# A change to a kernel

A Trainium2 kernel in Tile for eight cores. Each change is traced through the code before it is run; then its result is given, and at the end why.

## The inputs

From the reference program:

~~~python
D_MODEL = 1024
BATCH = 1
SEQ = 256
DEPTH = 1
HEAD_DIM = 64
NSA_KV_GROUPS = 2
NSA_HEADS = (D_MODEL // 2) // HEAD_DIM
NSA_HPG = NSA_HEADS // NSA_KV_GROUPS
NSA_WIDTH = NSA_HEADS * HEAD_DIM
NSA_BRANCHES = 3
CMP_BLOCK = 32
CMP_STRIDE = 16
CMP_HIDDEN = 256
SEL_BLOCK = 64
SEL_TOPN = 16
WINDOW = 512
DIFF_QK_DIM = 64
DIFF_V_DIM = 2 * DIFF_QK_DIM
DIFF_HEADS = (D_MODEL - NSA_WIDTH) // DIFF_V_DIM
DIFF_WIDTH = DIFF_HEADS * DIFF_V_DIM
MIX_WIDTH = NSA_WIDTH + DIFF_WIDTH
N_ATTN_HEADS = NSA_HEADS + DIFF_HEADS
OFF_NSA_KV = NSA_WIDTH
OFF_NSA_GATE = OFF_NSA_KV + NSA_BRANCHES * 2 * NSA_KV_GROUPS * HEAD_DIM
OFF_DIFF_Q = OFF_NSA_GATE + NSA_HEADS * NSA_BRANCHES
OFF_DIFF_K = OFF_DIFF_Q + DIFF_HEADS * 2 * DIFF_QK_DIM
OFF_DIFF_V = OFF_DIFF_K + DIFF_HEADS * 2 * DIFF_QK_DIM
IN_COLS = OFF_DIFF_V + DIFF_WIDTH
REL_BUCKETS = 32
REL_MAX_DIST = 128
PEER_HEADS = 8
PEER_NKEYS = 128
PEER_EXPERTS = PEER_NKEYS ** 2
PEER_TOPK = 16
PEER_QDIM = 256
QBLOCK = 128
def setup_float32(seed: int = 0) -> dict:
    key = jax.random.key(0)
    ks = jax.random.split(key, 22)
    f32 = jnp.float32
    L, D = DEPTH, D_MODEL
    def nrm(k, shape, sd):
        return sd * jax.random.normal(k, shape, f32)
    return {
        'x': nrm(ks[0], (BATCH, SEQ, D), 1.0),
        'c': nrm(ks[1], (BATCH, D), 1.0),
        'rel_bias': nrm(ks[2], (REL_BUCKETS, N_ATTN_HEADS), 0.5),
        'ada_w': nrm(ks[3], (L, D, 6 * D), 0.5 * D ** -0.5),
        'ada_b': nrm(ks[4], (L, 6 * D), 0.02),
        'norm1_g': 1.0 + nrm(ks[5], (L, D), 0.02),
        'norm2_g': 1.0 + nrm(ks[6], (L, D), 0.02),
        'w_in': nrm(ks[7], (L, D, IN_COLS), D ** -0.5),
        'w_out': nrm(ks[8], (L, MIX_WIDTH, D), MIX_WIDTH ** -0.5),
        'cmp_pos': nrm(ks[9], (L, 2, CMP_BLOCK, HEAD_DIM), 0.02),
        'cmp_w1': nrm(ks[10], (L, 2, CMP_BLOCK * HEAD_DIM, CMP_HIDDEN), (CMP_BLOCK * HEAD_DIM) ** -0.5),
        'cmp_w2': nrm(ks[11], (L, 2, CMP_HIDDEN, HEAD_DIM), CMP_HIDDEN ** -0.5),
        'lam_q1': nrm(ks[12], (L, DIFF_QK_DIM), 0.1),
        'lam_k1': nrm(ks[13], (L, DIFF_QK_DIM), 0.1),
        'lam_q2': nrm(ks[14], (L, DIFF_QK_DIM), 0.1),
        'lam_k2': nrm(ks[15], (L, DIFF_QK_DIM), 0.1),
        'diff_subln_g': 1.0 + nrm(ks[16], (L, DIFF_V_DIM), 0.02),
        'peer_wq': nrm(ks[17], (L, D, PEER_HEADS * PEER_QDIM), D ** -0.5),
        'peer_sub_keys': nrm(ks[18], (L, 2, PEER_NKEYS, PEER_QDIM // 2), (PEER_QDIM // 2) ** -0.5),
        'peer_u': nrm(ks[19], (L, PEER_EXPERTS, D), D ** -0.5),
        'peer_v': nrm(ks[20], (L, PEER_EXPERTS, D), 1.0),
        'final_g': 1.0 + nrm(ks[21], (D,), 0.02),
    }
def setup_float32(seed=0):
    import zlib
    import numpy as np
    out = dict(_drawn_inputs(seed))
    spreads = {}
    factors = {'norm1_g': 4.566,
     'cmp_pos': 22.009,
     'lam_q1': 2.972,
     'lam_q2': 21.916,
     'diff_subln_g': 19.554,
     'final_g': 7.544,
     'norm2_g': 3.745}
    for name, (base, spread) in spreads.items():
        noise = np.random.default_rng([zlib.crc32(name.encode()), seed]).standard_normal(out[name].shape)
        drawn = base * np.exp(spread * noise) if base else spread * noise
        out[name] = __import__('jax').numpy.asarray(drawn.astype(out[name].dtype))
    for name, factor in factors.items():
        out[name] = (out[name] * factor).astype(out[name].dtype)
    return out
def setup_inputs():
    return {k: jnp.asarray(v).astype(jnp.bfloat16) for k, v in setup_float32(0).items()}
~~~

## The kernel

This version passes the check below. Parts that the changes do not touch are left out, as marked.

~~~python
import math
import ml_dtypes
import numpy as np
import concourse.bass as bass
from concourse import mybir
A = mybir.AluOpType
F = mybir.ActivationFunctionType
X = mybir.AxisListType.X
BF = mybir.dt.bfloat16
F32 = mybir.dt.float32
I32 = mybir.dt.int32
CORES = ("core_a", "core_b", "hbm")
NEG = -1e30
def input_shard_spec():
    return {
        "c": (None, CORES),
        "ada_w": (None, CORES, None),
        "peer_u": (None, CORES, None),
        "peer_v": (None, CORES, None),
    }
def _consts():
    c = np.zeros((128, 128 * 4 + 2 + 512), np.float32)
# ... lines 23 to 35 left out
def _codes():
    t = [(a << 4) | b for a in range(2) for b in range(16)]
    t += [(a << 4) | b for a in (2, 3) for b in range(5)]
    t += [(a << 4) | b for a in range(4, 16) for b in range(3)]
    row = np.concatenate([np.arange(128), np.arange(128), np.array(t)]).astype(np.int32)
    return np.broadcast_to(row, (128, row.size)).copy()
LAM_INIT = 0.8 - 0.6 * math.exp(-0.3 * 0)
def kernel(tc, ins, outs):
    with tc.manual_schedule():
        _body(tc, ins, outs[0])
def _body(tc, ins, out):
    nc = tc.nc
    V, S, G, T, SY = nc.vector, nc.scalar, nc.gpsimd, nc.tensor, nc.sync
    mm = T.matmul
    cst = nc.inline_tensor(_consts(), name="cst")
    cstu = nc.inline_tensor(_codes(), name="cstu")
    gate = nc.dram_tensor("gate", [16, 1], F32)
    gateb = nc.dram_tensor("gateb", [16, 1], BF)
    dd = nc.dram_tensor("dtoep", [12, 512], BF)
    with tc.sbuf_pool(name="sb", bufs=1) as sb, tc.psum_pool(name="pa", bufs=4) as pa, tc.psum_pool(
        name="pb", bufs=2
    ) as pb, tc.psum_pool(name="pt", bufs=2) as ptp, tc.sbuf_pool(name="unp", bufs=2) as unp:
        def st(shape, dt, name, tag=None):
            return sb.tile(shape, dt, name=name, tag=tag or name)
        def PA(shape=(128, 512), dt=F32):
            return pa.tile(list(shape), dt, name="pa")
        def PB(shape=(128, 512), dt=F32):
            return pb.tile(list(shape), dt, name="pb")
        def PT(shape=(128, 1024), dt=BF):
            return ptp.tile(list(shape), dt, name="pt")
        cs = st([128, 514 + 512], BF, "cs")
        ccol = st([128, 1], BF, "ccol")
        xn = st([128, 2, 1024], BF, "xn", "xn")
# ... lines 69 to 71 left out
        S.dma_start(out=cs[:, 0:514], in_=cst[:, 0:514])
        SY.dma_start(out=ccol[:], in_=ins["c"].rearrange("o p -> p o"))
        xv = ins["x"].rearrange("o (j p) d -> p (o j) d", p=128)
        SY.dma_start(out=xn[:, 0], in_=xv[:, 0])
        SY.dma_start(out=ada1[:], in_=ins["ada_w"][0, :, 0:2048])
        SY.dma_start(out=xn[:, 1], in_=xv[:, 1])
        S.preload_act_table_set("natural_log_exp_and_others")
        S.dma_start(out=relx[0:32, :], in_=ins["rel_bias"][:, :])
        S.dma_start(out=cs[:, 514:1026], in_=cst[:, 514:1026])
        pid = SY.partition_id()
        pidG = G.partition_id()
        pidS = S.partition_id()
        ident, anti, iota, ones, vld, Eoh = (
            cs[:, 0:128], cs[:, 128:256], cs[:, 256:384], cs[:, 384:512], cs[:, 512:513], cs[:, 514:1026],
        )
# ... lines 87 to 92 left out
        W = ins["w_in"].rearrange("o (k p) n -> p (o k) n", p=128)
        wa = st([128, 8, 963], BF, "wa", "wa")
# ... lines 95 to 97 left out
        def load_w(dst, n, src):
            SY.dma_start(out=wa[:, :, dst : dst + n], in_=W[:, :, bass.ds(src, n)])
        w1 = st([128, 16, 64], BF, "w1")
        posr = st([16, 128], BF, "posr")
        ada2 = st([128, 4096], BF, "ada2")
        w2 = st([64, 2, 4, 64], BF, "w2")
        xo = st([32, 1024], BF, "xo")
        woN = st([128, 4, 1024], BF, "woN")
        woD = st([128, 4, 1024], BF, "woD")
        wq = st([128, 8, 256], BF, "wq")
        skr = st([128, 2, 128], BF, "skr")
        codes = st([128, 256 + 78], I32, "codes")
        vv = st([128, 16, 1024], BF, "vv")
        U = ins["peer_u"].rearrange("o (n p) d -> p (o n) d", p=128)
        Vd = ins["peer_v"].rearrange("o (n p) d -> p (o n) d", p=128)
        ngate = iter(range(16))
        def hold(ap):
            i = next(ngate)
            SY.dma_start(out=(gate if ap.dtype == F32 else gateb)[i : i + 1, :], in_=ap)
        mod1 = st([128, 8, 16], F32, "mod1")
        mod2 = st([128, 8, 32], F32, "mod2")
        hidA = st([64, 8, 30], BF, "hidA")
        rN = st([128, 8, 32], BF, "rN")
        rD = st([128, 8, 16], BF, "rD")
        H = st([128, 8, 8, 32], BF, "H")
        RT = [st([128, 3, 16], BF, f"RT{j}") for j in range(2)]
        GR = [st([128, 8, 256], BF, f"GR{j}") for j in range(2)]
        rR = [st([128, 8, 128], BF, f"rR{j}") for j in range(2)]
        fin = [st([128, 8, 128], BF, f"fin{j}") for j in range(2)]
        allb = [mod1, mod2, hidA, rN, rD, H, *RT, *GR, *rR, *fin]
        with tc.collective(replica_groups=[list(range(8))], shared_outs=[b[:] for b in allb], sems=len(allb)) as cc:
            sem = iter(cc.sems)
            def xchg(dst, src, **kw):
                s = next(sem)
                n = cc.remote_dma_broadcast_einops(dst, src, remote_sem=s, **kw)
                cc.wait_inc(s, n, acquire=[dst])
# ... lines 134 to 141 left out
            V.reciprocal(ce[:], ce[:])
            sil = st([128, 2], BF, "sil")
            V.tensor_mul(cf[:], ce[:], cf[:])
            V.tensor_copy(sil[:, 0:1], cf[:])
            V.tensor_sub(sil[:, 1:2], cf[:], sil[:, 0:1])
            ss = st([128, 2], F32, "ss")
            junk = st([128, 128], BF, "junk")
            hT = st([128, 8, 256], BF, "hT")
            rstd1 = st([128, 2], F32, "rstd1")
            XP = [PA() for _ in range(4)]
            def rsqrt(dst, src, tmp, scale):
                S.activation(tmp, src, F.Ln, scale=scale, bias=epst[:, 0:1])
                S.activation(dst, tmp, F.Exp, scale=-0.5)
            def xp(k):
                return XP[k // 2][:, (k % 2) * 256 : (k % 2) * 256 + 256]
            def x_half(j):
                S.activation(hT[:, 4 * j : 4 * j + 4].rearrange("p a b -> p (a b)"), xn[:, j], F.Square, accum_out=ss[:, j : j + 1])
                rsqrt(rstd1[:, j : j + 1], ss[:, j : j + 1], ss[:, j : j + 1], 1.0 / 1024)
                dhi = st([128, 128], BF, f"dhi{j}")
                dlo = st([128, 128], BF, f"dlo{j}")
                V.tensor_scalar_mul(dhi[:], ident, rstd1[:, j : j + 1])
                V.scalar_tensor_tensor(out=dlo[:], in0=ident, scalar=rstd1[:, j : j + 1], in1=dhi[:], op0=A.mult, op1=A.subtract)
                return dhi, dlo
            def x_mm(j, d, ks=range(8)):
                for k in ks:
                    for i in range(2):
                        mm(xp(k)[:, j * 128 : (j + 1) * 128], lhsT=xn[:, j, k * 128 : (k + 1) * 128], rhs=d[i][:], start=(i == 0), stop=(i == 1))
            wt = ptp.tile([128, 512], F32, name="pt")
            def warm(n):
                for _ in range(n):
                    mm(wt[:], lhsT=ident, rhs=cs[:, 0:512], start=True, stop=True)
            warm(5)
            d0 = x_half(0)
            x_mm(0, d0, range(4))
            pm = PB()
            for n in range(16):
                mm(pm[:, 2 * n : 2 * n + 2], lhsT=ada1[:, n * 128 : (n + 1) * 128], rhs=sil[:], start=True, stop=True)
            pd = PB()
            mm(pd[0:12, :], lhsT=relx[:], rhs=Eoh[0:33, :], start=True, stop=True)
            dsb = st([12, 512], BF, "dsb")
            m1s = st([128, 16], F32, "m1s")
            V.reduce_sum(m1s[:], pm[:, 0:32].rearrange("p (j h) -> p j h", h=2), axis=X)
            xchg(mod1[:], m1s[:], repeat="R p f -> S p R f")
            x_mm(0, d0, range(4, 8))
            d1 = x_half(1)
            V.tensor_copy(dsb[:], pd[0:12, :])
            G.dma_start(out=dd[:, :], in_=dsb[:])
            bN = st([128, 256], BF, "bN")
            base = dd[bass.ds(pidG, 1), 0:16]
            G.dma_start(out=bN[:], in_=bass.AP(dd, base.offset, [[1, 128], [1, 256]]))
            bD = st([128, 256], BF, "bD")
            base = dd[bass.ds(pidG // 2 + 8, 1), bass.ds((1 - pidG % 2) * 16, 16)]
            G.dma_start(out=bD[:], in_=bass.AP(dd, base.offset, [[32, 8], [1, 16], [1, 256]]))
            lamq = st([128, 4, 64], BF, "lamq")
            for i, n in enumerate(("lam_q1", "lam_k1", "lam_q2", "lam_k2")):
                G.dma_start(out=lamq[:, i, :], in_=ins[n][0, :].partition_broadcast(128))
            pv = PT()
            T.transpose(pv[:, 0:73], vrow[0:73, :], ident[0:73, 0:73])
            vt = st([128, 73], F32, "vt")
            V.tensor_copy(vt[:], pv[:, 0:73])
# ... lines 202 to 206 left out
            x_mm(1, d1)
            warm(4)
            load_w(0, 128, 512 + par * 128)
            hold(m1s[0:1, 0:1])
            SY.dma_start(out=posr[:], in_=ins["cmp_pos"].rearrange("o v (a b) d -> (o v) a (b d)", b=2)[bass.ds(par, 1)].rearrange("v a f -> (v a) f"))
            load_w(128, 64, 768 + g64)
            load_w(192, 64, 1024 + g64)
            SY.dma_start(
                out=w1[:],
                in_=ins["cmp_w1"].rearrange("o v (a p) h -> p (o v) a h", p=128)[:, bass.ds(par, 1), :, bass.ds((pid // 2) * 64, 64)].rearrange("p v a h -> p (v a) h"),
            )
            load_w(256, 64, pid * 64)
            load_w(579, 128, 1816 + d128)
            load_w(707, 128, 1304 + d128)
            load_w(576, 3, 1280 + pid * 3)
            load_w(320, 64, 896 + g64)
            load_w(384, 64, 1152 + g64)
# ... lines 224 to 240 left out
            def xf_(*ks):
                for k in ks:
                    S.activation(xf[:, k], xp(k), F.Identity, scale=a1[:, k : k + 1], bias=shA[:, k : k + 1])
                    if k % 2 == 0:
                        G.tensor_tensor(out=hL[:, k], in0=xf[:, k], in1=hT[:, k], op=A.subtract)
            def proj(c0, n=128, pool=PA, more=False):
                p = pool()
                for k in range(8):
                    mm(p[0:n, 0:256], lhsT=wa[:, k, c0 : c0 + n], rhs=hT[:, k], start=(k == 0), stop=(k == 7 and not more))
                return p
            def proj_lo(p, c0):
                for k in (0, 2, 4, 6, 1, 3, 5, 7):
                    mm(p[:, 0:256], lhsT=wa[:, k, c0 : c0 + 128], rhs=hL[:, k], start=False, stop=(k == 7))
            tok = st([128, 2, 256], BF, "tok")
            p = proj(0, pool=PB)
            S.copy(tok[0:64, 0, :], p[0:64, 0:256])
            V.tensor_copy(tok[64:128, 0, 0:255], p[0:64, 1:256])
            S.copy(tok[0:64, 1, :], p[64:128, 0:256])
            V.tensor_copy(tok[64:128, 1, 0:255], p[64:128, 1:256])
            p = proj(128, pool=PB)
            kT = st([128, 256], BF, "kT")
            S.copy(kT[:], p[:, 0:256])
            xf_(0, 1, 2, 3, 4, 5, 6, 7)
            pp_ = PT()
            T.transpose(pp_[:, 0:16], posr[:], ident[0:16, 0:16])
            posT = st([128, 16], BF, "posT")
            V.tensor_copy(posT[:], pp_[:, 0:16])
            ph = PB()
            for a in range(16):
                mm(ph[0:64, 0:30], lhsT=w1[:, a], rhs=tok[:, :, 2 * a : 2 * a + 225 : 16], start=(a == 0), stop=(a == 15))
            for a in range(16):
                mm(ph[0:64, 32:33], lhsT=w1[:, a], rhs=posT[:, a : a + 1], start=(a == 0), stop=(a == 15))
            p = proj(256, 64, pool=PB)
            qT = st([128, 256], BF, "qT")
            for k in (1, 3):
# ... lines 276 to 282 left out
            V.tensor_scalar(out=hu[:], in0=hu[:], scalar1=0.044715, scalar2=1.0, op0=A.mult, op1=A.add)
            V.tensor_mul(hu[:], hu[:], hx[:])
            V.tensor_scalar_max(hu[:], hu[:], -50.0)
            S.activation(hu[:], hu[:], F.Exp, scale=-2.0 * math.sqrt(2.0 / math.pi))
            V.tensor_scalar_add(hu[:], hu[:], 1.0)
            V.reciprocal(hu[:], hu[:])
            hid = st([64, 30], BF, "hid")
            V.tensor_mul(hid[:], hu[:], hx[:])
            xchg(hidA[:], hid[:], repeat="R p f -> S p R f")
            S.mul(qT[0:64, :], p[0:64, 0:256], 0.125)
            S.mul(qT[64:128, :], p[0:64, 0:256], 0.125)
            pdk = proj(579, 128, PB, True)
            hold(hu[0:1, 0:1])
            un0 = st([128, 2, 1024], BF, "un0", "xn")
            SY.dma_start(out=un0[:], in_=U[:, 0:2])
            SY.dma_start(out=ada2[:], in_=ins["ada_w"][0, :, 2048:6144])
            SY.dma_start(out=xo[:], in_=ins["x"][0, bass.ds(pid * 32, 32), :])
            SY.dma_start(out=woN[:], in_=ins["w_out"][0, 0:512].rearrange("(h p) n -> p h n", p=128))
            SY.dma_start(out=woD[:], in_=ins["w_out"][0, 512:1024].rearrange("(h p) n -> p h n", p=128))
            def maxes(segs, name):
                nm = st([128, len(segs)], F32, name + "m")
                for i, (ap, w) in enumerate(segs):
                    V.tensor_reduce(out=nm[:, i : i + 1], in_=ap, axis=X, op=A.max, negate=True)
                return nm
            def exps(segs, nm, name):
                sm = st([128, len(segs)], F32, name + "s")
                P = []
                for i, (ap, w) in enumerate(segs):
                    pt = st([128, w], BF, f"{name}p{i}")
                    S.activation(pt[:], ap, F.Exp, bias=nm[:, i : i + 1], accum_out=sm[:, i : i + 1])
                    P.append(pt)
                V.reciprocal(sm[:], sm[:])
                return P, sm
            def diag(scal, name):
                d = st([128, 128], BF, name)
                V.tensor_scalar_mul(d[:], ident, scal)
                return d
            def nsa_logits(j):
                w = 128 * (j + 1)
                L = [PA(), PA()]
                for b in range(2):
                    mm(L[b][:, 0:w], lhsT=anti, rhs=bN[:, 128 - 128 * j : 256], start=True, stop=False)
                    mm(L[b][:, 0:w], lhsT=qT[b * 64 : (b + 1) * 64, j * 128 : (j + 1) * 128], rhs=kT[b * 64 : (b + 1) * 64, 0:w], start=False, stop=True)
                return [(L[b][:, 0:w], w) for b in range(2)]
            def nsa_coef(j, sm):
                c = st([128, 2], F32, f"cf{j}")
                V.tensor_mul(c[:], sm[:], gt[:, j, 1:3])
                return [diag(c[:, i : i + 1], f"dn{j}{i}") for i in range(2)]
            def nsa_pt(j, P, dgn):
                pp = PA()
                for b in range(2):
                    for s in range(j + 1):
                        c = b * (j + 1) + s
                        mm(pp[:, c * 128 : (c + 1) * 128], lhsT=P[b][:, s * 128 : (s + 1) * 128], rhs=dgn[b][:], start=True, stop=True)
                pT_ = st([128, 256 * (j + 1)], BF, f"pT{j}")
                S.copy(pT_[:], pp[:, 0 : 256 * (j + 1)])
                return pT_
            def nsa_o(j, pT_):
                for b in range(2):
                    for s in range(j + 1):
                        c = b * (j + 1) + s
                        mm(pN[:, j * 128 : (j + 1) * 128], lhsT=vn[:, s, b * 128 : (b + 1) * 128], rhs=pT_[:, c * 128 : (c + 1) * 128], start=(c == 0), stop=False)
            uT = st([128, 16, 8, 128], BF, "uT")
            un1 = unp.tile([128, 2, 1024], BF, name="un")
            un = [un0[:], un1[:]]
            def u_t(e):
                pu = PT()
                for k in range(8):
                    T.transpose(pu[:, k * 128 : (k + 1) * 128], un[e // 2][:, e % 2, k * 128 : (k + 1) * 128], ident)
                return pu
            def u_e(e, pu, eng):
                dst = uT[:, e].rearrange("p k t -> p (k t)")
                if eng is V:
                    V.tensor_copy(dst, pu[:])
                else:
                    S.copy(dst, pu[:])
            def u_pair(i, ev=None):
                p0, p1 = u_t(2 * i), u_t(2 * i + 1)
                u_e(2 * i, p0, ev or V)
                u_e(2 * i + 1, p1, S)
# ... lines 363 to 387 left out
            kc = st([64, 15], BF, "kc")
            S.copy(kc[:], pk[0:64, bass.ds((pidS // 4) * 15, 15)])
            vc = st([15, 128], BF, "vc")
            for u in range(2):
                S.copy(vc[:, u * 64 : (u + 1) * 64], pk[0:15, bass.ds((pidS // 4) * 64 + 64, 64)])
            lp = st([128, 2, 64], F32, "lp")
            V.tensor_mul(lp[:], lamq[:, 0::2, :], lamq[:, 1::2, :])
            ls = st([128, 2], F32, "ls")
            V.reduce_sum(ls[:], lp[:], axis=X)
            S.activation(ls[:], ls[:], F.Exp)
            nlam = st([128, 1], F32, "nlam")
            V.tensor_sub(nlam[:], ls[:, 1:2], ls[:, 0:1])
            V.tensor_scalar_add(nlam[:], nlam[:], -LAM_INIT)
            LD = [PA(), PA()]
            for m in range(2):
                mm(LD[m][:, 0:256], lhsT=anti, rhs=bD[:], start=True, stop=False)
            for m in range(2):
                mm(LD[m][:, 0:256], lhsT=dqT[m * 64 : (m + 1) * 64].rearrange("p s i -> p (s i)"), rhs=dkT[m * 64 : (m + 1) * 64, :], start=False, stop=True)
            sd = [(LD[m][:, 0:256], 256) for m in range(2)]
            md_ = maxes(sd, "dif")
# ... lines 408 to 410 left out
            for j in range(2):
                p = PA()
                for k in range(8):
                    mm(p[:, 0:259], lhsT=hT[:, k, j * 128 : (j + 1) * 128], rhs=wa[:, k, 320:579], start=(k == 0), stop=(k == 7))
                pvs.append(p)
            PD, smd = exps(sd, md_, "dif")
            V.tensor_mul(smd[:, 1:2], smd[:, 1:2], nlam[:])
            dg = [diag(smd[:, m : m + 1], f"dg{m}") for m in range(2)]
            Lc = PA()
            for j in range(2):
                nb = 7 + 8 * j
                mm(Lc[:, j * 16 : j * 16 + nb], lhsT=anti, rhs=bN[:, 159 - 128 * j : 256 : 16], start=True, stop=False)
                mm(Lc[:, j * 16 : j * 16 + nb], lhsT=qT[0:64, j * 128 : (j + 1) * 128], rhs=kc[:, 0:nb], start=False, stop=True)
            pq = PA()
            for s in range(2):
                for m in range(2):
                    mm(pq[:, s * 128 : (s + 1) * 128], lhsT=PD[m][:, s * 128 : (s + 1) * 128], rhs=dg[m][:], start=(m == 0), stop=(m == 1))
            for j in range(2):
                p = pvs[j]
                V.tensor_scalar_max(gt[:, j], p[:, 256:259], -80.0)
                S.copy(vn[:, j, 256:384], p[:, 128:256])
            S.activation(gt[:], gt[:], F.Exp, scale=-1.0)
            sc = [(Lc[:, j * 16 : j * 16 + 7 + 8 * j], 7 + 8 * j) for j in range(2)]
            pdT = st([128, 256], BF, "pdT")
            V.tensor_copy(pdT[:], pq[:, 0:256])
            mc = maxes(sc, "cm")
            V.tensor_scalar_add(gt[:], gt[:], 1.0)
            V.reciprocal(gt[:], gt[:])
            V.tensor_mul(gt[:, 0, 0:1], gt[:, 0, 0:1], vld)
            pN = PB()
            dg1 = nsa_coef(1, sm1)
            Pc, smc = exps(sc, mc, "cm")
            po = PA()
            for s in range(2):
                mm(po[:, 0:128], lhsT=pdT[:, s * 128 : (s + 1) * 128], rhs=vn[:, s, 256:384], start=(s == 0), stop=(s == 1))
            so = st([128, 1], F32, "so")
            S.activation(junk[:], po[:, 0:128], F.Square, accum_out=so[:])
            rsqrt(so[:], so[:], so[:], 1.0 / 128)
            od = st([128, 128], BF, "od")
            V.tensor_copy(od[:], po[:, 0:128])
            dg0 = nsa_coef(0, sm0)
            dgo = diag(so[:, 0:1], "dgo")
            for j in (0, 1):
                p = pvs[j]
                V.tensor_copy(
                    vn[:, j, 0:256].rearrange("p (b u d) -> p b u d", b=2, u=2),
                    p[:, 0:128].rearrange("p (b d) -> p b d", b=2).unsqueeze(2).to_broadcast([128, 2, 2, 64]),
                )
            pT1 = nsa_pt(1, P1, dg1)
            pz = PA()
            mm(pz[:, 0:128], lhsT=od[:], rhs=dgo[:], start=True, stop=True)
            sD = st([128, 8, 16], BF, "sD")
            V.tensor_scalar_mul(sD[:], pz[:, 0:128].rearrange("p (s i) -> p s i", s=8), subg[:, 0:1])
            xchg(rD[:], sD[:], rearrange="R p S t -> S p R t")
            pT0 = nsa_pt(0, P0, dg0)
            V.tensor_mul(smc[:], smc[:], gt[:, :, 0])
            dgc = [diag(smc[:, j : j + 1], f"dgc{j}") for j in range(2)]
            nsa_o(1, pT1)
            pc_ = PB()
            for j in range(2):
                nb = 7 + 8 * j
                mm(pc_[0:nb, j * 128 : (j + 1) * 128], lhsT=Pc[j][:, 0:nb], rhs=dgc[j][:], start=True, stop=True)
            pTc = st([15, 256], BF, "pTc")
            V.tensor_copy(pTc[0:7, 0:128], pc_[0:7, 0:128])
            V.tensor_copy(pTc[:, 128:256], pc_[0:15, 128:256])
            mm(pN[:, 128:256], lhsT=vc[:, :], rhs=pTc[:, 128:256], start=False, stop=True)
            nsa_o(0, pT0)
            mm(pN[:, 0:128], lhsT=vc[0:7, :], rhs=pTc[0:7, 0:128], start=False, stop=True)
            sN = st([128, 8, 32], BF, "sN")
            S.copy(sN[:].rearrange("p s t -> p (s t)"), pN[:, 0:256])
            xchg(rN[:], sN[:], rearrange="R p S t -> S p R t")
            pm2 = PB()
            for n in range(32):
                mm(pm2[:, 2 * n : 2 * n + 2], lhsT=ada2[:, n * 128 : (n + 1) * 128], rhs=sil[:], start=True, stop=True)
            m2s = st([128, 32], F32, "m2s")
            V.reduce_sum(m2s[:], pm2[:, 0:64].rearrange("p (j h) -> p j h", h=2), axis=X)
            xchg(mod2[:], m2s[:], repeat="R p f -> S p R f")
            pxo = PT()
            for k in range(8):
                T.transpose(pxo[:, k * 32 : (k + 1) * 32], xo[:, k * 128 : (k + 1) * 128], ident[0:32, 0:32])
            xoT = st([128, 8, 32], F32, "xoT")
            V.tensor_copy(xoT[:].rearrange("p k t -> p (k t)"), pxo[:, 0:256])
            u_pair(0)
            def bk(ap, n=32):
                return ap.unsqueeze(2).to_broadcast([128, 8, n])
            def bt(ap, n=32):
                return ap.unsqueeze(1).to_broadcast([128, 8, n])
            unw = st([128, 4, 2, 1024], BF, "unw", "wa")
            un += [unw[:, i] for i in range(4)]
            for i in range(1, 4):
                SY.dma_start(out=un[i], in_=U[:, 2 * i : 2 * i + 2])
            hold(rN[0:1, 0, 0:1])
            SY.dma_start(out=wq[:], in_=ins["peer_wq"].rearrange("o (k p) n -> p (o k) n", p=128)[:, :, bass.ds(pid * 256, 256)])
            SY.dma_start(out=skr[:], in_=ins["peer_sub_keys"].rearrange("o v k d -> k (o v) d"))
            SY.dma_start(out=codes[:], in_=cstu[:, :])
            for i in range(4, 6):
                SY.dma_start(out=un[i], in_=U[:, 2 * i : 2 * i + 2])
            iotaR = st([128, 128, 16], BF, "iotaR", "hT")
            G.tensor_copy(iotaR[:], iota.unsqueeze(2).to_broadcast([128, 128, 16]))
            psk = PT()
            skT = st([128, 2, 128], BF, "skT")
            for p_ in range(2):
                T.transpose(psk[:, p_ * 128 : (p_ + 1) * 128], skr[:, p_], ident)
            V.tensor_copy(skT[:].rearrange("p a b -> p (a b)"), psk[:, 0:256])
            un6 = unp.tile([128, 2, 1024], BF, name="un")
            un7 = st([128, 2, 1024], BF, "un7", "xn")
            un += [un6[:], un7[:]]
            for i in range(6, 8):
                SY.dma_start(out=un[i], in_=U[:, 2 * i : 2 * i + 2])
            rN2 = st([128, 4, 32], BF, "rN2")
            V.tensor_copy(rN2[0:64], rN[0:64, 0::2, :])
            V.tensor_copy(rN2[64:128], rN[64:128, 1::2, :])
            md = st([128, 32], F32, "md")
            V.reduce_sum(md[:], mod2[:].rearrange("p r f -> p f r"), axis=X)
            V.tensor_add(md[:], md[:], bT[:, 16:48])
            gA, shF, gF = md[:, 0:8], md[:, 8:16], md[:, 24:32]
            a2 = st([128, 8], F32, "a2")
            V.tensor_scalar_add(a2[:], md[:, 16:24], 1.0)
            V.tensor_mul(a2[:], a2[:], vt[:, 56:64])
            pw = PB()
            for c in range(8):
                d = pw[:, c * 32 : (c + 1) * 32]
                for h in range(4):
                    mm(d, lhsT=woN[:, h, c * 128 : (c + 1) * 128], rhs=rN2[:, h], start=(h == 0), stop=False)
                for h in range(4):
                    mm(d, lhsT=woD[:, h, c * 128 : (c + 1) * 128], rhs=rD[:, 2 * h : 2 * h + 2].rearrange("p a b -> p (a b)"), start=False, stop=(h == 3))
            u_e(2, u_t(2), S)
            x1 = st([128, 8, 32], F32, "x1")
            V.tensor_mul(x1[:], pw[:, 0:256].rearrange("p (k t) -> p k t", k=8), bk(gA))
            V.tensor_add(x1[:], x1[:], xoT[:])
            def colnorm(xx, name, n):
                sq = st([128, 8, n], BF, name + "q")
                V.tensor_mul(sq[:], xx, xx)
                pn = PB()
                for k in range(8):
                    mm(pn[:, 0:n], lhsT=ones, rhs=sq[:, k], start=(k == 0), stop=(k == 7))
                r = st([128, n], F32, name + "r")
                rsqrt(r[:], pn[:, 0:n], r[:], 1.0 / 1024)
                return r
            r2 = colnorm(x1[:], "n2", 32)
            h2 = st([128, 8, 32], F32, "h2")
            V.tensor_mul(h2[:], x1[:], bk(a2[:]))
            pu3 = u_t(3)
            V.tensor_mul(h2[:], h2[:], bt(r2[:]))
            hs = st([128, 8, 32], BF, "hs")
            V.tensor_add(hs[:], h2[:], bk(shF))
            xchg(H[:], hs[:], repeat="R p k t -> S p R k t")
            u_e(3, pu3, V)
            u_pair(2)
            u_pair(3)
            hold(H[0:1, 7, 7, 31:32])
            for i in range(4):
                SY.dma_start(out=vv[:, 2 * i : 2 * i + 2], in_=Vd[:, 2 * i : 2 * i + 2])
            qp = st([128, 2, 2, 8, 16], BF, "qp")
            for p_ in range(2):
                pq_ = PB()
                for k in range(8):
                    mm(pq_[:, 0:256], lhsT=wq[:, k, p_ * 128 : (p_ + 1) * 128], rhs=H[:, :, k, :], start=(k == 0), stop=(k == 7))
                V.tensor_copy(qp[:, p_].rearrange("p j r i -> p r j i"), pq_[:, 0:256].rearrange("p (r j i) -> p r j i", r=8, j=2))
            act = st([128, 16, 256], BF, "act", "ada2")
            def umm(e2):
                p = PA()
                for i in range(2):
                    for k in range(8):
                        mm(p[:, i * 256 : (i + 1) * 256], lhsT=uT[:, 2 * e2 + i, k], rhs=H[:, :, k, :], start=(k == 0), stop=(k == 7))
                return p
            def gelu(e2, p):
                S.activation(act[:, 2 * e2 : 2 * e2 + 2].rearrange("p a t -> p (a t)"), p[:], F.Gelu_apprx_tanh)
            def uphase(e2):
                gelu(e2, umm(e2))
            iota16 = iota[:, 0:16]
            psb = []
            for j in range(2):
                p = PB()
                for p_ in range(2):
                    mm(p[:, p_ * 128 : (p_ + 1) * 128], lhsT=qp[:, p_, j].rearrange("p r i -> p (r i)"), rhs=skT[:, p_], start=True, stop=True)
                psb.append(p)
            zs = []
            rts_ = []
            def topk(j):
                v16 = st([128, 2, 16], F32, f"v16{j}")
                w_ = st([128, 2, 128], F32, f"w_{j}", ("ada1", "w1")[j])
                w2_ = st([128, 2, 128], F32, f"w2_{j}", ("w2", "xo")[j])
                yield
                V.scalar_tensor_tensor(out=w_[:].rearrange("p a b -> p (a b)").bitcast(I32), in0=psb[j][:, 0:256].bitcast(I32), scalar=-128, in1=codes[:, 0:256], op0=A.bitwise_and, op1=A.bitwise_or)
                for p_ in range(2):
                    yield
                    V.max(out=v16[:, p_, 0:8], in_=w_[:, p_])
                for p_ in range(2):
                    yield
                    V.match_replace(out=w2_[:, p_], in_to_replace=v16[:, p_, 0:8], in_values=w_[:, p_], imm_value=-3e38)
                for p_ in range(2):
                    yield
                    V.max(out=v16[:, p_, 8:16], in_=w2_[:, p_])
                cand = st([128, 78], F32, f"cand{j}")
                for o, a0, na, nb in ((0, 0, 2, 16), (32, 2, 2, 5), (42, 4, 12, 3)):
# ... lines 607 to 613 left out
                yield
                V.scalar_tensor_tensor(out=cand[:].bitcast(I32), in0=cand[:].bitcast(I32), scalar=-256, in1=codes[:, 256:334], op0=A.bitwise_and, op1=A.bitwise_or)
                cw = st([128, 78], F32, f"cw{j}")
                best = st([128, 16], F32, f"best{j}")
# ... lines 618 to 639 left out
                rt = st([128, 3, 16], BF, f"rt{j}")
                zs.append(z)
                oh = st([128, 2, 16, 16], BF, f"oh{j}")
                yield
# ... lines 644 to 647 left out
                with nc.allow_low_precision("small exact integers"):
                    V.reduce_sum(rt[:, 0:2], oh[:], axis=X)
                yield
                V.reciprocal(z[:], z[:])
                yield
                V.tensor_scalar_mul(rt[:, 2], be[:], z[:, 0:1])
                rts_.append(rt)
            def run(*gens):
                live = list(gens)
                while live:
                    for g in list(live):
                        try:
                            next(g)
                        except StopIteration:
                            live.remove(g)
            def steps(g, n):
                for _ in range(n):
                    next(g)
            def send_rt(j, rt):
                prt = PT()
                for q in range(3):
                    T.transpose(prt[0:16, q * 128 : (q + 1) * 128], rt[:, q], ident)
                rts = st([16, 3, 8, 16], BF, f"rts{j}")
                V.tensor_copy(rts[:].rearrange("k q s i -> k (q s i)"), prt[0:16, 0:384])
                xchg(RT[j][:], rts[:], rearrange="R k q S i -> S (R k) q i")
            late = st([128, 2, 2, 2048], BF, "late", "wa")
            wv = late[:, 0].rearrange("p j (e r i) -> p j e r i", e=16, r=8)
            o1 = late[:, 1, 0].rearrange("p (c t) -> p c t", t=16)
            o2 = late[:, 1, 1].rearrange("p (c t) -> p c t", t=16)
            GS = [st([128, 8, 16, 16], BF, f"GS{j}", ("woN", "hL")[j]) for j in range(2)]
            def onehots(j):
                def b(q):
                    return RT[j][:, q, :].unsqueeze(1).to_broadcast([128, 128, 16])
                V.tensor_tensor(out=o2, in0=iotaR[:], in1=b(1), op=A.is_equal)
                V.tensor_tensor(out=o1, in0=iotaR[:], in1=b(0), op=A.is_equal)
                V.tensor_tensor(out=o1, in0=o1, in1=b(2), op=A.mult)
            def gates_mm(j, g0=0, g1=4):
                for i4 in range(g0, g1):
                    pg = PB()
                    for i in range(4):
                        t = i4 * 4 + i
                        mm(pg[:, i * 128 : (i + 1) * 128], lhsT=o2[:, :, t], rhs=o1[:, :, t], start=True, stop=True)
                    S.copy(GS[j][:].rearrange("p s e t -> p t (s e)")[:, i4 * 4 : i4 * 4 + 4, :], pg[:].rearrange("p (t c) -> p t c", t=4))
                if g1 == 4:
                    xchg(GR[j][:], GS[j][:].rearrange("p s e t -> p s (e t)"), rearrange="R p S f -> S p R f")
            def load_v(lo, hi, ap):
                hold(ap)
                for i in range(lo, hi):
                    SY.dma_start(out=vv[:, 2 * i : 2 * i + 2], in_=Vd[:, 2 * i : 2 * i + 2])
            t0, t1 = topk(0), topk(1)
            p0, p1 = umm(0), umm(1)
            n = 8
            steps(t0, 8)
            while not rts_:
                next(t0, None)
                next(t1, None)
                n += 1
                if n == 17:
                    u_pair(4, S)
            p2 = umm(2)
            send_rt(0, rts_[0])
            run(t1)
            p3 = umm(3)
            S.preload_act_table_set("gelu_apprx_tanh_and_others")
            gelu(0, p0)
            gelu(1, p1)
            send_rt(1, rts_[1])
            gelu(2, p2)
            gelu(3, p3)
            u_pair(5, S)
            load_v(4, 6, RT[1][0:1, 0, 0:1])
            uphase(4)
            onehots(0)
            u_pair(6, S)
            gates_mm(0, 0, 2)
            u_pair(7, S)
            gates_mm(0, 2, 4)
            uphase(5)
            load_v(6, 8, GR[0][0:1, 0, 0:1])
            onehots(1)
            uphase(6)
            gates_mm(1, 0, 2)
            uphase(7)
            gates_mm(1, 2, 4)
            acv = act[:].rearrange("p e (r j i) -> p e r j i", r=8, j=2)
            sR = [st([128, 8, 8, 16], BF, f"sR{j}", ("woN", "woD")[j]) for j in range(2)]
            def weigh(j):
                gr = GR[j][:].rearrange("p r (e i) -> p e r i", e=16)
                for e in range(0, 16, 4):
                    V.tensor_mul(wv[:, j, e : e + 4], acv[:, e : e + 4, :, j, :], gr[:, e : e + 4])
            def vphase(j, mid=()):
# ... lines 739 to 745 left out
                for h in range(2):
# ... lines 747 to 749 left out
                    )
                xchg(rR[j][:], sR[j][:].rearrange("p s d t -> p s (d t)"), rearrange="R p S f -> S p R f")
            def final(j):
                pf = PB()
                for r in range(8):
                    mm(pf[:, 0:128], lhsT=ident, rhs=rR[j][:, r], start=(r == 0), stop=(r == 7))
                y = st([128, 8, 16], F32, f"y{j}")
                V.tensor_mul(y[:], pf[:, 0:128].rearrange("p (k t) -> p k t", k=8), bk(gF, 16))
# ... lines 758 to 763 left out
                yield
                py = PT()
                T.transpose(py[:, 0:128], yb[:].rearrange("p i k -> p (i k)"), ident)
                fs = st([128, 128], BF, f"fs{j}")
                V.tensor_copy(fs[:], py[:, 0:128])
                xchg(fin[j][:], fs[:], repeat="R p f -> S p R f")
                ov = out.rearrange("o (r j i) (k c) -> (o j) (i k) r c", r=8, j=2, k=8)
                for h in range(2):
                    (SY, S)[h].dma_start(out=ov[j][:, 4 * h : 4 * h + 4], in_=fin[j][:, 4 * h : 4 * h + 4])
            weigh(0)
            S.preload_act_table_set("natural_log_exp_and_others")
# ... lines 775 to 780 left out
~~~

## The check

Each version is built for the chip and then run in the instruction-level simulator with its race detector on. The run must end, and the outputs must be finite and agree with the reference within bounds. A version can fail by a data race, a semaphore race, a deadlock, NaN or inf, wrong values, a read of memory that it has not written, or a refusal by the build. The simulator fills memory that was never written with NaN and refuses most reads of bytes that still belong to an earlier tile. Tile gives a tile its slot at its first write; tiles of one tag take their slots in the order in which the code first writes them, while other ready work may be reordered; a deadlock over slots is found when the kernel is built. The race detector takes semaphore waits and drains, with what follows from them, as order. Queue order serves between TensorE's matmuls and transposes, except in the row-tile case below; on another engine it does not order a compute instruction's write after an earlier compute instruction's read, whatever the distance. It also counts as data races, when nothing orders them, two engines on one PSUM bank and 32-partition quadrant, reads included; two matmuls from different row tiles of one tiling mode into one bank and quadrant; and two Pool instructions in which different Q7 cores both read or both write the same 16 partitions, the cores being counted from each operand's start partition. A wait on an engine's compute instruction covers its earlier compute instructions. Most reads of SBUF or PSUM bytes last written under another tensor's name are refused, padding included.

## Change 1, to the kernel above

~~~diff
--- before.py
+++ after.py
@@ -166,10 +166,10 @@
                 for k in ks:
                     for i in range(2):
                         mm(xp(k)[:, j * 128 : (j + 1) * 128], lhsT=xn[:, j, k * 128 : (k + 1) * 128], rhs=d[i][:], start=(i == 0), stop=(i == 1))
-            wt = ptp.tile([128, 512], F32, name="pt")
-            def warm(n):
+            def warm(n, w=512):
+                wt = PT((128, 512), F32)
                 for _ in range(n):
-                    mm(wt[:], lhsT=ident, rhs=cs[:, 0:512], start=True, stop=True)
+                    mm(wt[:, 0:w], lhsT=ident, rhs=cs[:, 0:w], start=True, stop=True)
             warm(5)
             d0 = x_half(0)
             x_mm(0, d0, range(4))
@@ -292,6 +292,7 @@
             S.mul(qT[0:64, :], p[0:64, 0:256], 0.125)
             S.mul(qT[64:128, :], p[0:64, 0:256], 0.125)
             pdk = proj(579, 128, PB, True)
+            SY.dma_start(out=skr[:], in_=ins["peer_sub_keys"].rearrange("o v k d -> k (o v) d"))
             hold(hu[0:1, 0:1])
             un0 = st([128, 2, 1024], BF, "un0", "xn")
             SY.dma_start(out=un0[:], in_=U[:, 0:2])
@@ -431,6 +432,7 @@
                 S.copy(vn[:, j, 256:384], p[:, 128:256])
             S.activation(gt[:], gt[:], F.Exp, scale=-1.0)
             sc = [(Lc[:, j * 16 : j * 16 + 7 + 8 * j], 7 + 8 * j) for j in range(2)]
+            warm(2, 256)
             pdT = st([128, 256], BF, "pdT")
             V.tensor_copy(pdT[:], pq[:, 0:256])
             mc = maxes(sc, "cm")
@@ -443,6 +445,9 @@
             po = PA()
             for s in range(2):
                 mm(po[:, 0:128], lhsT=pdT[:, s * 128 : (s + 1) * 128], rhs=vn[:, s, 256:384], start=(s == 0), stop=(s == 1))
+            pm2 = PB()
+            for n in range(32):
+                mm(pm2[:, 2 * n : 2 * n + 2], lhsT=ada2[:, n * 128 : (n + 1) * 128], rhs=sil[:], start=True, stop=True)
             so = st([128, 1], F32, "so")
             S.activation(junk[:], po[:, 0:128], F.Square, accum_out=so[:])
             rsqrt(so[:], so[:], so[:], 1.0 / 128)
@@ -450,6 +455,7 @@
             V.tensor_copy(od[:], po[:, 0:128])
             dg0 = nsa_coef(0, sm0)
             dgo = diag(so[:, 0:1], "dgo")
+            warm(1, 256)
             for j in (0, 1):
                 p = pvs[j]
                 V.tensor_copy(
@@ -457,12 +463,22 @@
                     p[:, 0:128].rearrange("p (b d) -> p b d", b=2).unsqueeze(2).to_broadcast([128, 2, 2, 64]),
                 )
             pT1 = nsa_pt(1, P1, dg1)
+            m2s = st([128, 32], F32, "m2s")
+            V.reduce_sum(m2s[:], pm2[:, 0:64].rearrange("p (j h) -> p j h", h=2), axis=X)
+            xchg(mod2[:], m2s[:], repeat="R p f -> S p R f")
             pz = PA()
             mm(pz[:, 0:128], lhsT=od[:], rhs=dgo[:], start=True, stop=True)
             sD = st([128, 8, 16], BF, "sD")
             V.tensor_scalar_mul(sD[:], pz[:, 0:128].rearrange("p (s i) -> p s i", s=8), subg[:, 0:1])
             xchg(rD[:], sD[:], rearrange="R p S t -> S p R t")
             pT0 = nsa_pt(0, P0, dg0)
+            psk = PT()
+            skT = st([128, 2, 128], BF, "skT")
+            for p_ in range(2):
+                T.transpose(psk[:, p_ * 128 : (p_ + 1) * 128], skr[:, p_], ident)
+            pxo = PT()
+            for k in range(8):
+                T.transpose(pxo[:, k * 32 : (k + 1) * 32], xo[:, k * 128 : (k + 1) * 128], ident[0:32, 0:32])
             V.tensor_mul(smc[:], smc[:], gt[:, :, 0])
             dgc = [diag(smc[:, j : j + 1], f"dgc{j}") for j in range(2)]
             nsa_o(1, pT1)
@@ -470,53 +486,40 @@
             for j in range(2):
                 nb = 7 + 8 * j
                 mm(pc_[0:nb, j * 128 : (j + 1) * 128], lhsT=Pc[j][:, 0:nb], rhs=dgc[j][:], start=True, stop=True)
+            warm(3, 256)
             pTc = st([15, 256], BF, "pTc")
             V.tensor_copy(pTc[0:7, 0:128], pc_[0:7, 0:128])
             V.tensor_copy(pTc[:, 128:256], pc_[0:15, 128:256])
             mm(pN[:, 128:256], lhsT=vc[:, :], rhs=pTc[:, 128:256], start=False, stop=True)
             nsa_o(0, pT0)
             mm(pN[:, 0:128], lhsT=vc[0:7, :], rhs=pTc[0:7, 0:128], start=False, stop=True)
+            warm(4)
             sN = st([128, 8, 32], BF, "sN")
             S.copy(sN[:].rearrange("p s t -> p (s t)"), pN[:, 0:256])
-            xchg(rN[:], sN[:], rearrange="R p S t -> S p R t")
-            pm2 = PB()
-            for n in range(32):
-                mm(pm2[:, 2 * n : 2 * n + 2], lhsT=ada2[:, n * 128 : (n + 1) * 128], rhs=sil[:], start=True, stop=True)
-            m2s = st([128, 32], F32, "m2s")
-            V.reduce_sum(m2s[:], pm2[:, 0:64].rearrange("p (j h) -> p j h", h=2), axis=X)
-            xchg(mod2[:], m2s[:], repeat="R p f -> S p R f")
-            pxo = PT()
-            for k in range(8):
-                T.transpose(pxo[:, k * 32 : (k + 1) * 32], xo[:, k * 128 : (k + 1) * 128], ident[0:32, 0:32])
             xoT = st([128, 8, 32], F32, "xoT")
             V.tensor_copy(xoT[:].rearrange("p k t -> p (k t)"), pxo[:, 0:256])
+            V.tensor_copy(skT[:].rearrange("p a b -> p (a b)"), psk[:, 0:256])
+            xchg(rN[:], sN[:], rearrange="R p S t -> S p R t")
             u_pair(0)
+            pu2 = u_t(2)
+            u_e(2, pu2, S)
             def bk(ap, n=32):
                 return ap.unsqueeze(2).to_broadcast([128, 8, n])
             def bt(ap, n=32):
                 return ap.unsqueeze(1).to_broadcast([128, 8, n])
             unw = st([128, 4, 2, 1024], BF, "unw", "wa")
             un += [unw[:, i] for i in range(4)]
-            for i in range(1, 4):
+            un6 = unp.tile([128, 2, 1024], BF, name="un")
+            for i in range(1, 3):
                 SY.dma_start(out=un[i], in_=U[:, 2 * i : 2 * i + 2])
-            hold(rN[0:1, 0, 0:1])
+            hold(sN[0:1, 0, 0:1])
             SY.dma_start(out=wq[:], in_=ins["peer_wq"].rearrange("o (k p) n -> p (o k) n", p=128)[:, :, bass.ds(pid * 256, 256)])
-            SY.dma_start(out=skr[:], in_=ins["peer_sub_keys"].rearrange("o v k d -> k (o v) d"))
+            un += [un6[:]]
+            for i in range(3, 7):
+                SY.dma_start(out=un[i], in_=U[:, 2 * i : 2 * i + 2])
             SY.dma_start(out=codes[:], in_=cstu[:, :])
-            for i in range(4, 6):
-                SY.dma_start(out=un[i], in_=U[:, 2 * i : 2 * i + 2])
             iotaR = st([128, 128, 16], BF, "iotaR", "hT")
             G.tensor_copy(iotaR[:], iota.unsqueeze(2).to_broadcast([128, 128, 16]))
-            psk = PT()
-            skT = st([128, 2, 128], BF, "skT")
-            for p_ in range(2):
-                T.transpose(psk[:, p_ * 128 : (p_ + 1) * 128], skr[:, p_], ident)
-            V.tensor_copy(skT[:].rearrange("p a b -> p (a b)"), psk[:, 0:256])
-            un6 = unp.tile([128, 2, 1024], BF, name="un")
-            un7 = st([128, 2, 1024], BF, "un7", "xn")
-            un += [un6[:], un7[:]]
-            for i in range(6, 8):
-                SY.dma_start(out=un[i], in_=U[:, 2 * i : 2 * i + 2])
             rN2 = st([128, 4, 32], BF, "rN2")
             V.tensor_copy(rN2[0:64], rN[0:64, 0::2, :])
             V.tensor_copy(rN2[64:128], rN[64:128, 1::2, :])
@@ -534,7 +537,6 @@
                     mm(d, lhsT=woN[:, h, c * 128 : (c + 1) * 128], rhs=rN2[:, h], start=(h == 0), stop=False)
                 for h in range(4):
                     mm(d, lhsT=woD[:, h, c * 128 : (c + 1) * 128], rhs=rD[:, 2 * h : 2 * h + 2].rearrange("p a b -> p (a b)"), start=False, stop=(h == 3))
-            u_e(2, u_t(2), S)
             x1 = st([128, 8, 32], F32, "x1")
             V.tensor_mul(x1[:], pw[:, 0:256].rearrange("p (k t) -> p k t", k=8), bk(gA))
             V.tensor_add(x1[:], x1[:], xoT[:])
@@ -557,8 +559,10 @@
             xchg(H[:], hs[:], repeat="R p k t -> S p R k t")
             u_e(3, pu3, V)
             u_pair(2)
-            u_pair(3)
-            hold(H[0:1, 7, 7, 31:32])
+            hold(hs[0:1, 0, 0:1])
+            un7 = st([128, 2, 1024], BF, "un7", "xn")
+            un += [un7[:]]
+            SY.dma_start(out=un[7], in_=U[:, 14:16])
             for i in range(4):
                 SY.dma_start(out=vv[:, 2 * i : 2 * i + 2], in_=Vd[:, 2 * i : 2 * i + 2])
             qp = st([128, 2, 2, 8, 16], BF, "qp")
@@ -663,11 +667,13 @@
             def steps(g, n):
                 for _ in range(n):
                     next(g)
+            rtss = []
             def send_rt(j, rt):
                 prt = PT()
                 for q in range(3):
                     T.transpose(prt[0:16, q * 128 : (q + 1) * 128], rt[:, q], ident)
                 rts = st([16, 3, 8, 16], BF, f"rts{j}")
+                rtss.append(rts)
                 V.tensor_copy(rts[:].rearrange("k q s i -> k (q s i)"), prt[0:16, 0:384])
                 xchg(RT[j][:], rts[:], rearrange="R k q S i -> S (R k) q i")
             late = st([128, 2, 2, 2048], BF, "late", "wa")
@@ -702,6 +708,8 @@
                 next(t0, None)
                 next(t1, None)
                 n += 1
+                if n == 12:
+                    u_pair(3, S)
                 if n == 17:
                     u_pair(4, S)
             p2 = umm(2)
@@ -715,7 +723,7 @@
             gelu(2, p2)
             gelu(3, p3)
             u_pair(5, S)
-            load_v(4, 6, RT[1][0:1, 0, 0:1])
+            load_v(4, 6, rtss[1][0:1, 0, 0, 0:1])
             uphase(4)
             onehots(0)
             u_pair(6, S)
@@ -723,7 +731,7 @@
             u_pair(7, S)
             gates_mm(0, 2, 4)
             uphase(5)
-            load_v(6, 8, GR[0][0:1, 0, 0:1])
+            load_v(6, 8, GS[0][0:1, 7, 15, 15:16])
             onehots(1)
             uphase(6)
             gates_mm(1, 0, 2)
~~~

### Trace

1. The hunks, in the diff's order.
 - `warm`: takes a fresh `PT` tile per call (tag "pt", 2 slots), with a width `w`.
 - The `skr` DMA moves up, after `pdk`.
 - `warm(2, 256)` is added before `pdT`.
 - The `pm2` matmuls (tag "pb") move up, after `po`.
 - `warm(1, 256)` is added after `dgo`.
 - `m2s` and the `mod2` exchange move ahead of `rD`'s.
 - The `psk` and `pxo` transposes (tag "pt") move up, after `pT0`.
 - `warm(3, 256)` and `warm(4)` are added. The `xoT` and `skT` copies sit after them, and the `rN` exchange after those.
 - `pu2 = u_t(2)` and `u_e(2, pu2, S)` go directly after `u_pair(0)`.
 - The SY loads of `un[i]` become `range(1, 3)` and `range(3, 7)`. `un6` is created earlier, and `un[7]` (tag "xn") is loaded later.
 - The holds read `sN`, `hs`, `rtss[1]` and `GS[0]` in place of received buffers.
 - `u_pair(3)` moves into the top-k loop at `n == 12`.

2. `warm`: a `(128, 512)` F32 tile is 2048 bytes per partition, as is the 1024-element BF tile of the same tag, so each is one bank. `mm(wt[:, 0:w], lhsT=ident, rhs=cs[:, 0:w], ...)` reads the constants loaded at the start. Nothing reads `wt`; its slot is free once its matmuls end. The operands are legal.

3. `skr`: the tile has its own tag and one DMA, now earlier than `T.transpose(psk..., skr[:, p_], ident)`. The later DMA is removed, so there is one writer and it comes before the read.

4. `pm2`: it reads `ada2`, whose DMA is written after `hold(hu...)`, and `sil`. Both precede it. In tag "pb", `pN = PB()` is called earlier, but its first write is in `nsa_o(1, pT1)`. The first writes therefore run `pm2`, `pN`, `pc_`. `V.reduce_sum(m2s[:], ...)` stands before `nsa_o(1, ...)`, so `pm2` can give up its slot while `pN` keeps the other, and `pc_` takes the freed one. No cycle there.

5. Exchange order: `xchg` takes `next(sem)`, so `mod2` takes the semaphore that `rD` took. Every core runs the same code, and each call uses one semaphore of its own with its own `wait_inc`. The number of calls is unchanged, so nothing is shared.

6. Could the "pt" slots lock? `psk` takes slot 0 and `pxo` slot 1, say. `warm(3, 256)` then needs one of them freed, and the freeing reads are `V.tensor_copy(xoT...)` and `V.tensor_copy(skT...)`, written after `warm(4)`.
 - VectorE's work before those copies is `smc`, the `dgc` diagonals and two `pTc` copies.
 - The `pTc` copies need only `pc_`, whose matmuls stand on TensorE before `warm(3)`.
 - Neither freeing copy needs `pN` or `sN`. VectorE can therefore reach both while TensorE waits, after which `warm(3)` and `warm(4)` each get a slot.
 
 The wait points one way only: TensorE on VectorE. Since VectorE's ready work may be scheduled while TensorE's tile waits for its slot, the build has a way through.

7. `u_pair(0)` reads `un[0]`, that is `un0`, loaded by `SY.dma_start(out=un0[:], in_=U[:, 0:2])` long before. It fills `uT[:, 0]` and `uT[:, 1]`. This part holds.

8. Next, `pu2 = u_t(2)`. In `u_t`, `T.transpose(pu[:, k * 128 : (k + 1) * 128], un[e // 2][:, e % 2, ...], ident)` with `e = 2` gives `un[1][:, 0, ...]`. At this line the list is still `un = [un0[:], un1[:]]`, so the index exists and names `un1`.
 Which line has written `un1`? The printed writer is the loop `for i in range(1, 3): SY.dma_start(out=un[i], in_=U[:, 2 * i : 2 * i + 2])`. Its first trip, `i = 1`, loads `U[:, 2:4]` into `un1`, and it stands below `u_e(2, pu2, S)`.
 In the version before, `u_e(2, u_t(2), S)` came after the `pw` matmuls, far below the loop `range(1, 4)`. The move carried the read over the load, and the load stayed behind.

9. Can anything order that DMA before the transpose? Dependencies follow the order in which accesses are written. The transposes come first, so the DMA is the later write and waits for them. For `k = 0`, a middle `k = 3` and `k = 7`, the columns `0:128`, `384:512` and `896:1024` of `un1[:, 0]` are all read before any write. `un1` is the first tile of pool `unp`, and a tile gets its slot at its first write, so at the read it holds no data of its own.
 Lines 363 to 387 are left out and sit between the creation of `un1` and this read; a load there would make the printed `i = 1` trip redundant. The printed lines show only the one load.

10. The remaining list: `un6` is the second "un" tile in a pool of two slots, and it is appended as `un[6]` after the four `unw` views, before `range(3, 7)`. `un7` (tag "xn") follows as `un[7]`, written after `u_pair(0)`, the last reader of `un0`. The indices 0 to 7 agree with `U[:, 2*i : 2*i+2]`, and `unw` is read for the last time by `u_pair(5, S)`, before `late` in `onehots(0)`.

11. `u_pair(3, S)` at `n == 12`: `n` starts at 8 and rises by one each trip, so the fourth trip meets it, before the trip at 17 that already supplied `uT[:, 8:10]` to `umm(4)`. It fills `uT[:, 6:8]`, first used in `umm(3)` after the loop.

12. Holds: `sN`, `hs`, `rts1` and `GS[0]` are BF, so they go to `gateb`, one row each, with the count still six. `GS[0][0:1, 7, 15, 15:16]` is written by the copy with `i4 = 3` in `gates_mm(0, 2, 4)`, which precedes it. The arrival waits stay inside `xchg`.

13. Weighing: the slot inversion of step 6 resolves, and the indices of steps 10 and 11 agree. The read in step 8 stands ahead of the only printed write of `un1`, on every schedule, and would be met at the first transpose of `u_t(2)`, before any resulting NaN could travel through `uT[:, 2]` to `umm(1)`. The forecast is a failure by a read of memory that was never written.

Verdict before the run: it reads memory that it has not written, or goes out of bounds (chance of passing: 4 in 100).

### Result

The version produced NaN or inf.

~~~text
concourse.bass_interp.WorkerFailure: Worker process crashed during simulation: 1 (exit code 1), 2 (exit code 1), 3 (exit code 1), 4 (exit code 1), 5 (exit code 1), 6 (exit code 1), 7 (exit code 1), 8 (exit code 1)
Worker 1 raised bass_rust.NonfiniteError: pt_752 has 131072 nan elements, 100%
(The other workers' errors are in this exception's `raised`, and on stderr.)
~~~

## Trying a fix

Step 8 found it: `pt_752` has 131072 = 128 × 1024 NaN elements, a full `PT` tile, as `u_t(2)` makes by transposing unwritten `un1`. The `U[:, 2:4]` load must precede that read; placing it at `un1`'s creation keeps the moved transposes early.

~~~diff
--- before.py
+++ after.py
@@ -347,4 +347,5 @@
             un1 = unp.tile([128, 2, 1024], BF, name="un")
             un = [un0[:], un1[:]]
+            SY.dma_start(out=un[1], in_=U[:, 2:4])
             def u_t(e):
                 pu = PT()
@@ -511,6 +512,5 @@
             un += [unw[:, i] for i in range(4)]
             un6 = unp.tile([128, 2, 1024], BF, name="un")
-            for i in range(1, 3):
-                SY.dma_start(out=un[i], in_=U[:, 2 * i : 2 * i + 2])
+            SY.dma_start(out=un[2], in_=U[:, 4:6])
             hold(sN[0:1, 0, 0:1])
             SY.dma_start(out=wq[:], in_=ins["peer_wq"].rearrange("o (k p) n -> p (o k) n", p=128)[:, :, bass.ds(pid * 256, 256)])
~~~

The load of `un1` is now written before `u_t(2)`, so the transposes wait for real data. It is the first write in tag "un", whose two slots serve `un1` and `un6`, so no space is added and no slot wait arises. The other `un` loads precede their reads, and the holds stay at six. What remains is a fault hidden behind the NaN, such as a race in the reordered exchanges. Chance of passing: 85 in 100.

The patched version passed the check.

The run confirms that loading `un1` above `u_t(2)` removes the NaN and that no second fault showed; the patched version was not run on a chip. The patch cures the fault: real data now precedes the read. The moved transposes and every other hunk stay. Directly above `pu2 = u_t(2)` would have served too. The hunks passed together, so no single one is proven alone.

## Why change 1 failed

The deciding rule comes from the code's order and the check's NaN fill: dependencies follow written order, so a load written below a read waits for that read and cannot feed it. Before the change, `u_e(2, u_t(2), S)` stood below the `range(1, 4)` loop, and the transposes waited for the `i = 1` load.

On a chip (not run) the values would be harmed too: `uT[:, 2]` would be built from stale bytes, no later printed line rewrites it, and `umm(1)` uses it for the expert activations.

The trace in hindsight. Step 8 decided it. Step 13 has the right place but the wrong kind of failure: the check did not refuse the read at the first transpose, it reported NaN over the whole `PT` tile that the read filled. Step 12's "The arrival waits stay inside `xchg`" is false: `cc.wait_inc` executes nothing there, and later accesses of the `acquire=[dst]` buffer wait. Step 9 left open a load in the omitted lines; the result makes one very unlikely. Step 6's slot doubt leaned on VectorE's work going on while TensorE waits; the patched version keeps those `warm` and "pt" lines, so it did not lock. Six holds, the `n == 12` trip and the `un` indices recount correctly.

To carry over. When a change moves a read of a staged tile earlier, resolve its index at the new place and check that the load filling that tile is written above it, because a load written below only waits for the read.
